# A change to a kernel

A Trainium2 kernel in Tile. Each change is traced through the code before it is run; then its result is given, and at the end why.

## The inputs

From the reference program:

~~~python
D_MODEL = 1024
BATCH = 1
SEQ = 2048
DEPTH = 1
DEC_BATCH = 1
DEC_SEQ = 2048
PAST_LEN = 128
N_MEM = 256
HEAD_DIM = 64
D_HYENA = 512
D_CONF = 256
D_XATTN = 256
N_XHEADS = D_XATTN // HEAD_DIM
D_MIX = D_HYENA + D_CONF + D_XATTN
SHORT_K = 3
CONF_K = 31
FILT_BANDS = 16
FILT_EMB = 1 + 2 * FILT_BANDS
FILT_HIDDEN = 64
DECAY_TARGET = 1e-2
FAST_DECAY_PCT = 0.3
SLOW_DECAY_PCT = 1.5
EPS = 1e-6
P_HY_U = 3 * D_HYENA
P_HY_G = D_HYENA
P_CF_GLU = 2 * D_CONF
P_CF_G = D_CONF
P_XA_Q = D_XATTN
P_XA_G = D_XATTN
D_IN = P_HY_U + P_HY_G + P_CF_GLU + P_CF_G + P_XA_Q + P_XA_G
SPLITS = (P_HY_U,
          P_HY_U + P_HY_G,
          P_HY_U + P_HY_G + P_CF_GLU,
          P_HY_U + P_HY_G + P_CF_GLU + P_CF_G,
          P_HY_U + P_HY_G + P_CF_GLU + P_CF_G + P_XA_Q)
kernel_name = "hybrid_hyena_conformer_memattn_encoder"
_drawn_inputs = setup_inputs
def setup_inputs(seed: int = 0) -> dict:
    key = jax.random.key(seed)
    ks = iter(jax.random.split(key, 40))
    def nrm(shape, scale):
        return jax.random.normal(next(ks), shape, jnp.float32) * scale
    def gain(shape):
        return 1.0 + nrm(shape, 0.02)
    return {
        "x_prompt": nrm((BATCH, SEQ, D_MODEL), 1.0),
        "x_sample": nrm((DEC_BATCH, DEC_SEQ, D_MODEL), 1.0),
        "mem_prompt": nrm((BATCH, N_MEM, D_MODEL), 1.0),
        "mem_sample": nrm((DEC_BATCH, N_MEM, D_MODEL), 1.0),
        "norm_g": gain((DEPTH, D_MODEL)),
        "mem_norm_g": gain((DEPTH, D_MODEL)),
        "w_in": nrm((DEPTH, D_MODEL, D_IN), D_MODEL ** -0.5),
        "hy_short_w": nrm((DEPTH, SHORT_K, P_HY_U), SHORT_K ** -0.5),
        "hy_short_b": nrm((DEPTH, P_HY_U), 0.01),
        "hy_f_w1": nrm((DEPTH, FILT_EMB, FILT_HIDDEN), FILT_EMB ** -0.5),
        "hy_f_b1": nrm((DEPTH, FILT_HIDDEN), 0.1),
        "hy_f_fr1": 1.0 + nrm((DEPTH, FILT_HIDDEN), 0.05),
        "hy_f_w2": nrm((DEPTH, FILT_HIDDEN, FILT_HIDDEN), FILT_HIDDEN ** -0.5),
        "hy_f_b2": nrm((DEPTH, FILT_HIDDEN), 0.1),
        "hy_f_fr2": 1.0 + nrm((DEPTH, FILT_HIDDEN), 0.05),
        "hy_f_w3": nrm((DEPTH, FILT_HIDDEN, FILT_HIDDEN), FILT_HIDDEN ** -0.5),
        "hy_f_b3": nrm((DEPTH, FILT_HIDDEN), 0.1),
        "hy_f_fr3": 1.0 + nrm((DEPTH, FILT_HIDDEN), 0.05),
        "hy_f_w4": nrm((DEPTH, FILT_HIDDEN, 2 * D_HYENA), 0.03 * FILT_HIDDEN ** -0.5),
        "hy_skip": nrm((DEPTH, D_HYENA), 0.1),
        "cf_dw_w": nrm((DEPTH, CONF_K, D_CONF), CONF_K ** -0.5),
        "cf_dw_b": nrm((DEPTH, D_CONF), 0.01),
        "cf_ln_g": gain((DEPTH, D_CONF)),
        "cf_ln_b": nrm((DEPTH, D_CONF), 0.01),
        "xa_w_kv": nrm((DEPTH, D_MODEL, 2 * D_XATTN), D_MODEL ** -0.5),
        "w_out": nrm((DEPTH, D_MIX, D_MODEL), D_MIX ** -0.5),
        "final_g": gain((D_MODEL,)),
    }
def setup_inputs(seed=0):
    import zlib
    import numpy as np
    out = dict(_drawn_inputs(seed))
    spreads = {}
    factors = {'norm_g': 8.0,
     'mem_norm_g': 64.0,
     'hy_short_b': 25.333,
     'hy_f_b1': 3.551,
     'hy_f_fr1': 8.0,
     'hy_f_fr2': 8.0,
     'hy_f_fr3': 8.0,
     'cf_dw_b': 64.0,
     'cf_ln_g': 64.0,
     'cf_ln_b': 64.0,
     'final_g': 7.837}
    for name, (base, spread) in spreads.items():
        noise = np.random.default_rng([zlib.crc32(name.encode()), seed]).standard_normal(out[name].shape)
        drawn = base * np.exp(spread * noise) if base else spread * noise
        out[name] = __import__('jax').numpy.asarray(drawn.astype(out[name].dtype))
    for name, factor in factors.items():
        out[name] = (out[name] * factor).astype(out[name].dtype)
    return out
~~~

## The kernel

This version passes the check below. Parts that the changes do not touch are left out, as marked.

~~~python
import math
from collections import deque
from contextlib import ExitStack
import numpy as np
import concourse.bass as bass
import concourse.tile as tile
from concourse import mybir
from concourse._compat import with_exitstack
F32 = mybir.dt.float32
F32R = mybir.dt.float32r
BF16 = mybir.dt.bfloat16
AF = mybir.ActivationFunctionType
ALU = mybir.AluOpType
AX = mybir.AxisListType
P = 128
L = 2048
D = 1024
KC = D // P
NB = 4
TB = 512
EPS = 1e-6
CK = 31
CH = CK // 2
MAGIC = 12582912.0
C1, C2, C3 = 6.28125, 0.0019350051879882812, 3.0199159819e-07
PI_SAFE = 3.1415925
COL_X0, COL_X1, COL_V, COL_ZH = 0, 512, 1024, 1536
COL_CV, COL_CG, COL_ZC, COL_Q, COL_ZX = 2048, 2304, 2560, 2816, 3072
def _tables():
# ... lines 30 to 47 left out
    k1 = np.arange(64)
    phi = 2 * np.pi * ((m[:32, :, None] * k1[None, None, :]) % 4096) / 4096
    c, sn = np.cos(phi), np.sin(phi)
    t1 = np.zeros((2, 2, 32, 32, 2, 2, 64))
# ... lines 52 to 56 left out
    ct, st = c.transpose(2, 1, 0) / 4096, sn.transpose(2, 1, 0) / 4096
    t4[0, :, :, 0], t4[1, :, :, 0] = ct, -st
    t4[0, :, :, 1], t4[1, :, :, 1] = st, ct
    kk = np.arange(32)
    ph = 2 * np.pi * ((m[:, :, None] * kk[None, None, :]) % 4096) / 4096
    tf = np.zeros((2, 64, 32, 2, 2, 32))
    for q in range(2):
        tf[q, :, :, q, 0], tf[q, :, :, q, 1] = np.cos(ph)[:, q::2], -np.sin(ph)[:, q::2]
        tf[q, :, :, q, 1, 0] = ((-1.0) ** n1)[:, None]
    psi = 2 * np.pi * ((n2[:, None] * n2[None, :]) % 64) / 64
    cp, sp = np.cos(psi), np.sin(psi)
    def s2(cc, ss):
        return np.block([[cc, -ss], [ss, cc]])
    def s3(cc, ss):
        return np.block([[cc, ss], [-ss, cc]])
    cpr, spr = cp[:, ::-1], sp[:, ::-1]
    kz = s2(cp, sp)
    kz[64:] = 0
    th = 2 * np.pi * n2[:, None] / 128
    kh = np.zeros((128, 128))
    kh[64:, :64] = np.cos(th) * cp - np.sin(th) * sp
    kh[64:, 64:] = -np.cos(th) * sp - np.sin(th) * cp
    stab = np.stack([s2(cp, sp), s2(cpr, spr), s3(cp.T, sp.T), s3(cpr.T, spr.T), kz, kh], axis=1)
    out = {
        "zt": zt.reshape(66, L), "negt": negt, "delta": np.tile(deltas[None], (128, 1)),
        "t1": t1.reshape(128, 32, 256), "t4": t4.reshape(128, 64, 64), "tf": tf.reshape(128, 32, 128),
        "stab": stab, "ident": np.eye(128),
    }
    return {k: np.ascontiguousarray(v, dtype=f32) for k, v in out.items()}
@with_exitstack
def kernel_body(ctx: ExitStack, tc: tile.TileContext, a: dict):
    nc = tc.nc
    LEAD, BR, FR, PF = 8, 7, 1.0, 0
    AQ = 22
    NBT, F5, F2, ML, LP, HB = 6, 2, 3, 0, 1, 4
    PS = bass.MemoryType.PSUM
    xs = (a["x_prompt"], a["x_sample"])
    mems = (a["mem_prompt"], a["mem_sample"])
    outs = (a["y0"], a["y1"])
    dram = ctx.enter_context(tc.tile_pool(name="dram", bufs=1, space=bass.MemoryType.DRAM))
    HD = [[dram.tile([P, L + 2 * CH], F32, name=f"hd{g}{c}") for c in range(2)] for g in range(2)]
    SZ = [[dram.tile([P, L], F32, name=f"sz{g}{c}") for c in range(2)] for g in range(2)]
    QS = [[dram.tile([2, 64, 2, L], F32R, name=f"qs{g}{c}") for c in range(2)] for g in range(2)]
    ZX = [[dram.tile([P, L], F32, name=f"zx{g}{c}") for c in range(2)] for g in range(2)]
    KB = [dram.tile([P, 2048], F32R, name=f"kb{g}") for g in range(2)]
    VT = [dram.tile([P, 1536], F32R, name=f"vt{g}") for g in range(2)]
    YN = [[dram.tile([P, L], F32, name=f"yn{g}{c}") for c in range(2)] for g in range(2)]
    UU = dram.tile([32, 4, P, 2, 2, 32], F32, name="uu")
    GG = dram.tile([32, 4, P, 2, 64], F32, name="gg")
    XF = dram.tile([64, 2, 33, 512], F32, name="xf")
    X1 = dram.tile([64, 2, 65, 512], F32, name="x1d")
    AA = dram.tile([64, 2, 65, 512], F32, name="aa")
    const = ctx.enter_context(tc.tile_pool(name="const", bufs=1))
    tiny = ctx.enter_context(tc.tile_pool(reuse_waits="tile", name="tiny", bufs=4))
    ident = const.tile([P, P], F32, name="ident")
    va = const.tile([P, 70], F32, name="va")
    vb = const.tile([P, 68], F32, name="vb")
    nc.gpsimd.dma_start(ident, a["ident"])
    nc.gpsimd.dma_start(va, a["va"])
    ones = const.tile([P, P], F32R, name="ones")
    one = const.tile([P, 1], F32, name="one")
    nc.gpsimd.memset(one, 1.0 / 256)
    nc.scalar.copy(ones, one.broadcast_to([P, P]))
    wf = const.tile([P, 384], F32, name="wf")
    dk = const.tile([P, TB + 32], F32, name="dk")
    eps = const.tile([P, 1], F32, name="eps")
    nc.gpsimd.memset(eps, EPS)
    mhalf = const.tile([P, 1], F32, name="mhalf")
    nc.gpsimd.memset(mhalf, -0.5)
    cnt = [0]
    def nm(s):
        cnt[0] += 1
        return f"{s}_{cnt[0]}"
    def psum(c, **tags):
        pools = {t: c.enter_context(tc.tile_pool(reuse_waits="tile", name=nm("ps" + t), bufs=b, space=PS)) for t, b in tags.items()}
        def mk(t):
            return lambda: pools[t].tile([P, TB], F32, tag=t, name=nm(t))
        return [mk(t) for t in tags]
    bgq, fq = deque(), deque()
    def bg(n, q=bgq):
        for _ in range(min(n, len(q))):
            q.popleft()()
    def split(hi, lo, src, sub_eng=None):
        nc.scalar.copy(hi, src)
        (sub_eng or nc.gpsimd).tensor_tensor(lo, src, hi.bitcast(F32), op=ALU.subtract)
    def rstd_of(src, junk):
        ss = tiny.tile([P, 1], F32, tag="ss", name=nm("ss"))
        nc.scalar.activation(junk, src, AF.Square, accum_out=ss)
        nc.vector.tensor_scalar(ss, ss, 1.0 / D, EPS, op0=ALU.mult, op1=ALU.add)
        nc.gpsimd.tensor_tensor(ss, ss, mhalf, op=ALU.pow)
        return ss
    def parts(tp, u):
        for s in range(2):
            r, ro = slice(64 * s, 64 * s + 64), slice(64 - 64 * s, 128 - 64 * s)
            nc.scalar.copy(u[s][r, :], tp[r, :])
            nc.vector.tensor_tensor(u[s][ro, :], tp[r, :], u[s][r, :].bitcast(F32), op=ALU.subtract)
    with ExitStack() as c1:
        pj, tr, ms = psum(c1, pj=2, tr=2, ms=4)
        xtp = c1.enter_context(tc.tile_pool(reuse_waits="tile", name="xtp", bufs=4))
        bigp = c1.enter_context(tc.tile_pool(reuse_waits="tile", name="bigp", bufs=3))
        wp = c1.enter_context(tc.tile_pool(reuse_waits="tile", name="wp", bufs=8))
        smp = c1.enter_context(tc.tile_pool(reuse_waits="tile", name="smp", bufs=6))
        bgp = c1.enter_context(tc.tile_pool(reuse_waits="tile", name="bgp", bufs=2))
        def big(n=2048, dt=F32):
            return bigp.tile([P, n], dt, tag="big", name=nm("big"))
        def sm(n=TB, dt=F32):
            return smp.tile([P, n], dt, tag="sm", name=nm("sm"))
        def bt(n=TB, dt=F32):
            return bgp.tile([P, n], dt, tag="bg", name=nm("bg"), bufs=NBT)
        def ft(n=TB):
            return bgp.tile([P, n], F32, tag=f"f{n}", name=nm("f"), bufs=F5 if n == TB else F2)
        def cf_background(g):
            def start(st, b, c):
                hb = bt(TB + 2 * CH)
                nc.sync.dma_start(hb, HD[g][c][:, b * TB:b * TB + TB + 2 * CH])
                acc = bt()
                nc.gpsimd.tensor_scalar(acc, hb[:, 0:TB], vb[:, c:c + 1], vb[:, 62 + c:63 + c],
                                        op0=ALU.mult, op1=ALU.add)
                st["h", c], st["a", c] = hb, acc
            def tap(st, c, k):
                nc.vector.scalar_tensor_tensor(
                    st["a", c], st["h", c][:, k:k + TB], vb[:, 2 * k + c:2 * k + c + 1], st["a", c],
                    op0=ALU.mult, op1=ALU.add)
            def mean(src, tmp):
                mp, hi, lo = ms(), bt(TB, F32R), bt(TB, F32R)
                nc.gpsimd.tensor_tensor(tmp, src[0], src[1], op=ALU.add)
                split(hi, lo, tmp)
                nc.tensor.matmul(mp, ones, hi, start=True, stop=False)
                nc.tensor.matmul(mp, ones, lo, start=False, stop=True)
                return mp
            def center(st):
                mp = mean([st["a", c] for c in range(2)], st["h", 0][:, 0:TB])
                for c in range(2):
                    nc.vector.tensor_tensor(st["a", c], st["a", c], mp, op=ALU.subtract)
            def var(st):
                for c in range(2):
                    st["q", c] = st["h", c][:, 0:TB]
                    nc.scalar.activation(st["q", c], st["a", c], AF.Square)
                vp = mean([st["q", c] for c in range(2)], st["q", 1])
                nc.scalar.activation(st["q", 0], vp, AF.Sqrt, bias=eps)
            def norm(st):
                nc.vector.reciprocal(st["q", 0], st["q", 0])
            def fin(st, c):
                acc = st["a", c]
                nc.gpsimd.tensor_tensor(acc, acc, st["q", 0], op=ALU.mult)
                nc.scalar.activation(acc, acc, AF.Silu, bias=vb[:, 66 + c:67 + c], scale=vb[:, 64 + c:65 + c])
            def outp(st, b, c):
                z = st["q", 1 - c]
                nc.sync.dma_start(z, SZ[g][c][:, b * TB:(b + 1) * TB])
                acc = st["a", c]
                nc.gpsimd.tensor_tensor(acc, acc, z, op=ALU.mult)
                nc.sync.dma_start(YN[g][c][:, b * TB:(b + 1) * TB], acc)
            for b in range(NB):
                st = {}
                for c in range(2):
                    bgq.append(lambda st=st, b=b, c=c: start(st, b, c))
                for k in range(1, CK):
                    for c in range(2):
                        bgq.append(lambda st=st, c=c, k=k: tap(st, c, k))
                for f in (center, var, norm):
                    bgq.append(lambda st=st, f=f: f(st))
                bgq.append(lambda st=st, b=b: (fin(st, 0), fin(st, 1)))
                bgq.append(lambda st=st, b=b: (outp(st, b, 0), outp(st, b, 1)))
        def filter_background():
            fb = big(2048, F32R)
            w4h, w4l, h2h, h2l = (fb[:, i * TB:(i + 1) * TB] for i in range(4))
            def start():
                raw = ft()
                nc.sync.dma_start(raw, a["wf"][:, 384:896])
                split(w4h, w4l, raw)
                nc.sync.dma_start(wf, a["wf"][:, 0:384])
                nc.sync.dma_start(dk[:, 0:TB], a["delta"])
                nc.sync.dma_start(dk[:, TB:TB + 32], a["negt"])
                for t in (h2h, h2l):
                    nc.scalar.activation(t, dk[:, 0:TB], AF.Copy, scale=0.0)
            fw = (wf[0:66, 0:128], wf[:, 128:256], wf[:, 256:384])
            W = 256
            def mlp(st, b, ly):
                if ly == 0:
                    st["h"] = ft(W)
                    nc.sync.dma_start(st["h"][0:66, :], a["zt"][:, b * W:(b + 1) * W])
                h, rows = st["h"], 66 if ly == 0 else P
                ps = ms()
                nc.tensor.matmul(ps[:, 0:W], fw[ly], h[0:rows, :], start=True, stop=True)
                y = ft(W)
                nc.vector.tensor_scalar(y, ps[:, 0:W], va[:, 64 + 2 * ly:65 + 2 * ly], va[:, 65 + 2 * ly:66 + 2 * ly],
                                        op0=ALU.add, op1=ALU.mult)
                k = h
                nc.gpsimd.tensor_scalar(k, y, 1.0 / (2 * math.pi), MAGIC, op0=ALU.mult, op1=ALU.add)
                nc.gpsimd.tensor_scalar(k, k, -MAGIC, 1.0, op0=ALU.add, op1=ALU.mult)
                for cst in (C1, C2, C3):
                    nc.vector.scalar_tensor_tensor(y, k, -cst, y, op0=ALU.mult, op1=ALU.add)
                nc.gpsimd.tensor_scalar(y, y, PI_SAFE, -PI_SAFE, op0=ALU.min, op1=ALU.max)
                if ly < 2:
                    nc.scalar.activation(y, y, AF.Sin)
                    st["h"] = y
                else:
                    nc.scalar.activation(y, y, AF.Sin)
                    for q in range(2):
                        r = slice(q * 64, (q + 1) * 64)
                        hv = [t.rearrange("p (n j) -> p n j", j=64)[r, :, q * 32:(q + 1) * 32] for t in (h2h, h2l)]
                        split(hv[0], hv[1], y[r, :].rearrange("p (n j) -> p n j", n=8))
            def taps(st, b, n):
                n2p = b * 4 + n
                if n % 2 == 0:
                    st["tf"] = ft(W)
                    nc.sync.dma_start(st["tf"], a["tf"][:, n2p:n2p + 2, :].rearrange("p n k -> p (n k)"))
                pw, hs = ms(), slice(n * P, (n + 1) * P)
                nc.tensor.matmul(pw, h2h[:, hs], w4h, start=True, stop=False)
                nc.tensor.matmul(pw, h2h[:, hs], w4l, start=False, stop=False)
                nc.tensor.matmul(pw, h2l[:, hs], w4h, start=False, stop=True)
                fl = ft()
                nc.scalar.activation(fl, dk[:, 0:TB], AF.Exp, scale=dk[:, TB + n2p:TB + n2p + 1])
                nc.vector.tensor_tensor(fl, pw, fl, op=ALU.mult)
                if n2p == 0:
                    sk = ft()
                    nc.sync.dma_start(sk[0:1, 0:TB], a["hy_skip"])
                    nc.gpsimd.memset(fl[32:33, :], 0.0)
                    nc.vector.tensor_tensor(fl[0:1, :], fl[0:1, :], sk[0:1, 0:TB], op=ALU.add)
                px = ms()
                nc.tensor.matmul(px, st["tf"][:, (n % 2) * P:(n % 2 + 1) * P], fl, start=True, stop=True)
                nc.scalar.copy(fl, px)
                nc.sync.dma_start(XF[2 * n2p:2 * n2p + 2, :, 0:32, :].rearrange("n r k c -> (n r) k c"), fl)
            fq.append(start)
            for b in range(8):
                st = {}
                for ly in range(3):
                    fq.append(lambda st=st, b=b, ly=ly: mlp(st, b, ly))
                for n in range(4):
                    fq.append(lambda st=st, b=b, n=n: taps(st, b, n))
        xt = {}
        def normed(xb, src, rows_, g0):
            sq, ss = [], tiny.tile([P, 2], F32, tag="ss2", name=nm("ss"))
            acc = tiny.tile([P, 4], F32, tag="ss4", name=nm("acc"))
            for j in range(4):
                sq.append(bt())
                nc.sync.dma_start(sq[j], rows_[j // 2 * P:(j // 2 + 1) * P, j % 2 * TB:(j % 2 + 1) * TB])
                nc.scalar.activation(sq[j], sq[j], AF.Square, accum_out=acc[:, j:j + 1])
            for k in range(0, KC, 4):
                nc.sync.dma_start(xb[:, k:k + 4, :], src[:, k:k + 4, :])
            nc.vector.tensor_tensor(ss, acc[:, 0:4:2], acc[:, 1:4:2], op=ALU.add)
            nc.vector.tensor_scalar(ss, ss, 1.0 / D / 65536, EPS / 65536, op0=ALU.mult, op1=ALU.add)
            nc.gpsimd.tensor_tensor(ss, ss, mhalf.broadcast_to([P, 2]), op=ALU.pow)
            r = ms()[:, 0:256]
            for t in range(2):
                dg = sq[0][:, t * P:(t + 1) * P]
                nc.vector.tensor_scalar(dg, ident, ss[:, t:t + 1], None, op0=ALU.mult)
                nc.tensor.matmul(r[:, t * P:(t + 1) * P], ones.bitcast(F32), dg, start=True, stop=True)
            for k in range(KC):
                nc.vector.scalar_tensor_tensor(xb[:, k, :], xb[:, k, :], va[:, g0 + k:g0 + k + 1], r,
                                               op0=ALU.mult, op1=ALU.mult)
        def load_x(g, tb, mid=None):
            xn = []
            for h in range(2):
                if h and mid:
                    mid()
                xn.append(big().rearrange("p (k t) -> p k t", k=KC))
                normed(xn[h], a["xt"][g, tb, h], xs[g][0, tb * TB + h * 256:tb * TB + (h + 1) * 256, :], 0)
            return xn
        def build_xt(tb, xn):
            xh = xtp.tile([P, KC, TB], F32R, tag="xh", name=nm("xh"))
            xl = xtp.tile([P, KC, TB], F32R, tag="xl", name=nm("xl"))
            for h in range(2):
                hs = slice(h * 256, (h + 1) * 256)
                for k in range(0, KC, 4):
                    ks = slice(k, k + 4)
                    nc.scalar.copy(xh[:, ks, hs], xn[h][:, ks, :])
                    (nc.gpsimd if k < LP else nc.vector).tensor_tensor(
                        xl[:, ks, hs], xn[h][:, ks, :], xh[:, ks, hs].bitcast(F32), op=ALU.subtract)
            xt[tb] = (xh, xl)
        def load_w(col, first=False):
            r = []
            for h in range(2):
                raw = sm()
                nc.sync.dma_start(raw, a["win"][col // P, :, h * 512:(h + 1) * 512])
                for q in range(2):
                    hi = wp.tile([P, 256], F32R, tag="whi", name=nm("whi"))
                    lo = wp.tile([P, 256], F32R, tag="wlo", name=nm("wlo"))
                    split(hi, lo, raw[:, q * 256:(q + 1) * 256], sub_eng=nc.vector if first and q else None)
                    r.append((hi, lo))
            return r
        def proj(w, tb, n=TB):
            ps = pj()
            xh, xl = xt[tb]
            for t0 in range(0, TB, n):
                ts_ = slice(t0, t0 + n)
                for k in range(KC):
                    hi, lo = (t[:, (k % 2) * P:(k % 2 + 1) * P] for t in w[k // 2])
                    nc.tensor.matmul(ps[:, ts_], hi, xh[:, k, ts_], start=k == 0, stop=False)
                    nc.tensor.matmul(ps[:, ts_], hi, xl[:, k, ts_], start=False, stop=False)
                    nc.tensor.matmul(ps[:, ts_], lo, xh[:, k, ts_], start=False, stop=k == KC - 1)
            return ps
        LAG = 64
        def hy_conv(st, ps, ch, tb, dst=None):
            pt = sm(578)
            if tb == 0:
# ... lines 353 to 369 left out
        def scatter(pm, tok, n):
            return pm.rearrange("p (b a) -> p a b", a=32)[:, tok // 64:(tok + n) // 64, :]
        def rows(ap):
            return ap.rearrange("p (a b) -> p a b", b=64)
        def perm_out(pm, dst, ch, g):
            nc.sync.dma_start(dst[:, ch, :, g, :].rearrange("n c t -> c n t"), pm.rearrange("p (n t) -> p n t", t=64))
        def gate(u, tb, cv):
            out, o, e = cv
            v = scatter(u, tb * TB - LAG + o, e - o)
            nc.gpsimd.tensor_tensor(v, v, out, op=ALU.mult)
        def hy_u(g, i):
            st = {}
            def x1(tb, ps):
                if tb == 0:
                    st["u"] = big()
                hy_conv(st, ps, 4 + i, tb, st["u"])
            def v(tb, ps):
                gate(st["u"], tb, hy_conv(st, ps, 8 + i, tb))
                if tb == NB - 1:
                    for s in range(2):
                        nc.sync.dma_start(UU[:, i, :, s, g, :].rearrange("n c t -> c n t"),
                                          st["u"].rearrange("p (n s t) -> p n s t", s=2, t=32)[:, :, s, :])
            return [(COL_X1 + i * P, x1), (COL_V + i * P, v)]
        def hy_g(g, i):
            st = {}
            def z(tb, ps):
                if tb == 0:
                    st["u"] = big()
                nc.scalar.activation(scatter(st["u"], tb * TB, TB), rows(ps), AF.Silu)
            def x0(tb, ps):
                gate(st["u"], tb, hy_conv(st, ps, i, tb))
                if tb == NB - 1:
                    perm_out(st["u"], GG, i, g)
            return [(COL_ZH + i * P, z), (COL_X0 + i * P, x0)]
        def cf(g, i, small):
            st = {}
            def gt(tb, ps):
                if tb == 0:
                    zt = sm(CH)
                    nc.gpsimd.memset(zt, 0.0)
                    nc.sync.dma_start(HD[g][i][:, 0:CH], zt)
                    nc.sync.dma_start(HD[g][i][:, L + CH:L + 2 * CH], zt)
                    if not small:
                        st["s"] = big()
                st[tb] = sm() if small else st["s"][:, tb * TB:(tb + 1) * TB]
                nc.scalar.activation(st[tb], ps, AF.Sigmoid)
            def cv(tb, ps):
                nc.vector.tensor_tensor(st[tb], ps, st[tb], op=ALU.mult)
                if small:
                    nc.sync.dma_start(HD[g][i][:, CH + tb * TB:CH + (tb + 1) * TB], st[tb])
                elif tb % 2:
                    ds_ = slice((tb - 1) * TB, (tb + 1) * TB)
                    nc.sync.dma_start(HD[g][i][:, CH + (tb - 1) * TB:CH + (tb + 1) * TB], st["s"][:, ds_])
            return [(COL_CG + i * P, gt), (COL_CV + i * P, cv)]
        def silu_out(dst, col):
            def f(tb, ps):
                z = sm()
                nc.scalar.activation(z, ps, AF.Silu)
                nc.sync.dma_start(dst[:, tb * TB:(tb + 1) * TB], z)
            return (col, f)
        def xa_q(g, i):
            def f(tb, ps):
                qh, ql = sm(TB, F32R), sm(TB, F32R)
                nc.scalar.activation(qh, ps, AF.Copy, scale=0.125)
                nc.vector.scalar_tensor_tensor(ql, ps, 0.125, qh.bitcast(F32), op0=ALU.mult, op1=ALU.subtract)
                for j, q in enumerate((qh, ql)):
                    nc.sync.dma_start(QS[g][i][j, :, :, tb * TB:(tb + 1) * TB].rearrange("r h t -> h r t").bitcast(F32),
                                      q.bitcast(F32))
            return (COL_Q + i * P, f)
        def kv_background():
            st = {}
            def norm(g):
                st["m", g] = big().rearrange("p (k t) -> p k t", k=KC)
                normed(st["m", g], a["mt"][g], mems[g][0], 8)
                st["p", g] = ms(), ms()
            def fetch(k):
                raw, wh, wl = sm(), bt(TB, F32R), bt(TB, F32R)
                nc.sync.dma_start(raw, a["xa_w_kv"][0, k * P:(k + 1) * P, :])
                split(wh, wl, raw)
                st["w", k] = wh, wl
            def accum(k):
                wh, wl = st["w", k]
                for g in range(2):
                    m = sm(TB, F32R)
                    mh, ml = m[:, 0:256], m[:, 256:512]
                    split(mh, ml, st["m", g][:, k, :], sub_eng=nc.vector)
                    for s, ps in enumerate(st["p", g]):
                        ss = slice(s * P, (s + 1) * P)
                        for j, (m_, w_) in enumerate(((mh, wh), (mh, wl), (ml, wh))):
                            nc.tensor.matmul(ps, m_[:, ss], w_, start=k == 0 and j == 0, stop=k == KC - 1 and j == 2)
            def store(g):
                kv = bt()
                vt = big(1536, F32R)
                vv = vt.rearrange("p (i j m x c) -> p i j m x c", i=2, j=2, m=2, x=3)
                nc.gpsimd.memset(vt.bitcast(F32), 0.0)
                for s, ps in enumerate(st["p", g]):
                    ss = slice(s * 256, (s + 1) * 256)
                    nc.scalar.copy(kv[:, ss], ps[:, 0:256])
                    split(vv[:, :, 0, s, 0:3:2, :], vv[:, :, 1, s, 0:3:2, :],
                          ps[:, 256:512].rearrange("p (i h c) -> p i h c", i=2, h=2), sub_eng=nc.vector)
                nc.sync.dma_start(VT[g].bitcast(F32), vt.bitcast(F32))
                pk = tr()
                for i in range(2):
                    for s in range(2):
                        nc.tensor.transpose(pk[:, i * 256 + s * P:i * 256 + (s + 1) * P],
                                            kv[:, s * 256 + i * P:s * 256 + (i + 1) * P], ident)
                kt = big(2048, F32R)
                kb = kt.rearrange("p (h q m) -> p h q m", h=4, q=2)
                for h in range(4):
                    r = slice(64 * (h % 2), 64 * (h % 2) + 64)
                    ro = slice(64 - 64 * (h % 2), 128 - 64 * (h % 2))
                    src = pk[r, (h // 2) * 256:(h // 2 + 1) * 256]
                    nc.scalar.copy(kb[r, h, 0, :], src)
                    nc.scalar.copy(kb[ro, h, 0, :], src)
                    nc.vector.tensor_tensor(kb[0:64, h, 1, :], src, kb[r, h, 0, :].bitcast(F32), op=ALU.subtract)
                    nc.gpsimd.memset(kb[64:128, h, 1, :].bitcast(F32), 0.0)
                nc.sync.dma_start(KB[g].bitcast(F32), kt.bitcast(F32))
            bgq.append(lambda: norm(0))
            bgq.append(lambda: (norm(1), fetch(0)))
            for k in range(KC):
                bgq.append(lambda k=k: (fetch(k + 1) if k < KC - 1 else None, accum(k)))
            for g in range(2):
                bgq.append(lambda g=g: store(g))
        def a_background():
            st = [{} for _ in range(LEAD)]
            def load(n):
                st[n]["u"] = bt().rearrange("p (k t) -> p k t", k=4)
                nc.sync.dma_start(st[n]["u"], UU[n].rearrange("k c s g t -> c k (s g t)"))
                t1, tt = ft(256), bt(TB, F32R)
                nc.sync.dma_start(t1, a["t1"][:, n, :])
                st[n]["t"] = tt[:, 0:256], tt[:, 256:512]
                split(*st[n]["t"], t1)
            def trans(n):
                tp = tr()
                for k in range(4):
                    nc.tensor.transpose(tp[:, k * P:(k + 1) * P], st[n]["u"][:, k, :], ident)
                st[n]["x"] = bt(TB, F32R), bt(TB, F32R)
                parts(tp, st[n]["x"])
            def mult(n, s):
                px, xo = ms(), ft()
                for j, t in enumerate(st[n]["t"]):
                    nc.tensor.matmul(px, t[:, s * P:(s + 1) * P], st[n]["x"][s], start=j == 0, stop=j == 1)
                (nc.scalar.copy if s else nc.vector.tensor_copy)(xo, px)
                nc.sync.dma_start(X1[2 * n + s, :, 0:64, :], xo)
            bgq.append(lambda: load(0))
            for n in range(LEAD):
                bgq.append(lambda n=n: (trans(n), load(n + 1) if n + 1 < LEAD else None))
                for s in range(2):
                    bgq.append(lambda n=n, s=s: mult(n, s))
        QUEUE = {(0, 0): [kv_background], (0, 4): [lambda: cf_background(0)], (1, 0): [filter_background],
                 (1, 4): [lambda: cf_background(1)],
                 (1, AQ): [a_background]}
        due = [0.0, 0.0]
        def background(rate, frate):
            for j, (r, q) in enumerate(((rate, bgq), (frate, fq))):
                due[j] += r
                bg(int(due[j]), q)
                due[j] -= int(due[j])
        seq = []
        for g in range(2):
            ch = [cf(g, 0, g == 0)] if g == 0 else [[c] for c in cf(g, 0, False)]
            ch += [[c] for c in cf(g, 1, False)]
            ch += [[silu_out(SZ[g][i], COL_ZC + i * P)] for i in range(2)]
            ch += [[c] for i in range(4) for c in hy_u(g, i)]
            ch += [[c] for i in range(4) for c in hy_g(g, i)]
            xa = [c for i in range(2) for c in (silu_out(ZX[g][i], COL_ZX + i * P), xa_q(g, i))]
            ch += [[xa[0]], [xa[1]], xa[2:4]] if g == 0 else [[c] for c in xa]
            seq += [(g, n, cs) for n, cs in enumerate(ch)]
        ready = {}
        def prefetch(idx):
            if idx < len(seq) and idx not in ready:
                ready[idx] = [load_w(col, idx == 0) for col, _ in seq[idx][2]]
        xn = load_x(0, 0, lambda: prefetch(0))
        n = 0
        for idx, (g, n_, cs) in enumerate(seq):
            if n_ == 0:
                n = 0
            if True:
                first, last = idx == 0, g == 0 and (idx + 1 == len(seq) or seq[idx + 1][0] == 1)
                prefetch(idx)
                ws = ready.pop(idx)
                if first:
                    nc.scalar.dma_start(vb, a["vb"])
                    build_xt(0, xn)
                    xn = load_x(0, 1)
                for tb in range(NB):
                    if first and tb > 0:
                        build_xt(tb, xn)
                        xn = load_x(0, tb + 1) if tb < NB - 1 else None
                    for w, (_, f) in zip(ws, cs):
                        f(tb, proj(w, tb, 256 if first and tb < HB else TB))
                    if last:
                        build_xt(tb, xn)
                        xn = load_x(1, tb + 1) if tb < NB - 1 else None
                    else:
                        background(BR * len(cs), FR)
                    if tb == 2 and not last and g == 0 and idx + 2 < len(seq) and seq[idx + 2][0] == 1:
                        xn = load_x(1, 0)
                    if tb == PF:
                        prefetch(idx + 1)
                n += len(cs)
                for f in QUEUE.get((g, n - 1 if g else n - 2), ()):
                    f()
        bg(len(fq), fq)
        bg(len(bgq))
    wop = ctx.enter_context(tc.tile_pool(reuse_waits="tile", name="wop", bufs=1))
    wo = [[wop.tile([P, D], F32R, name=f"wo{j}{k}") for k in range(KC)] for j in range(2)]
    woh, wol = wo
    ynp = wop.tile([P, 4, 2, L], F32, name="ynp")
    with ExitStack() as c2:
        ms, tr, pa, po_ = psum(c2, ms=2, tr=3, pa=2, po=1)
        sp = c2.enter_context(tc.tile_pool(reuse_waits="tile", name="sp2", bufs=2))
        def tl_(tag, bufs, n=TB, dt=F32):
            return sp.tile([P, n], dt, tag=tag, name=nm(tag), bufs=bufs)
        def t_in():
            return tl_("in", 10)
        def t_out():
            return tl_("o", 5)
        kvs = {}
        def load_kv(g):
            kt, vt = ((woh[0:2], (woh[3], wol[4])), (wol[0:2], wol[2:4]))[g]
            for i in range(2):
                nc.gpsimd.dma_start(kt[i], KB[g][:, i * 1024:(i + 1) * 1024])
                nc.gpsimd.dma_start(vt[i][:, 0:768], VT[g][:, i * 768:(i + 1) * 768])
            kvs[g] = ([t.rearrange("p (h q m) -> p h q m", h=2, q=2) for t in kt],
                      [t[:, 0:768].rearrange("p (j m c) -> p j m c", j=2, m=2) for t in vt])
        qn = [0]
        def queries(g, i, tb):
            qt = (woh[2], wol[5])[qn[0] % 2]
            qn[0] += 1
            nc.gpsimd.dma_start(qt.rearrange("p (h t) -> p h t", h=2),
                                QS[g][i][:, :, :, tb * TB:(tb + 1) * TB].rearrange("q r h t -> (q r) h t"))
            return qt
        pn = [0]
        pts = ((wol[6], wol[7]), (woh[4], woh[5]), (woh[6], woh[7]), (wol[0], wol[1]), (wol[2], wol[3]))
        def attention(g, i, tb, qy):
# ... lines 606 to 610 left out
            for u in range(2):
                pth, ptl = (x.rearrange("p (k t) -> p k t", k=4) for x in pts[pn[0] % (5 if pn[0] < 10 else 3)])
                pn[0] += 1
                for t in range(2):
                    sc = ms()
                    for h in range(2):
                        q0 = h * TB + u * 256 + t * P
                        for j in range(2):
                            nc.tensor.matmul(sc[:, h * 256:(h + 1) * 256], qt[:, q0:q0 + P], kb[i][:, h, j, :],
                                             start=j == 0, stop=j == 1)
                    mx = tiny.tile([P, 2], F32, tag="mx", name=nm("mx"))
                    se = tiny.tile([P, 2], F32, tag="se", name=nm("se"))
                    nc.vector.tensor_reduce(mx, sc.rearrange("p (h m) -> p h m", h=2), axis=AX.X, op=ALU.max,
                                            negate=True)
                    e = ynp[:, en // 2, en % 2, (2 * u + t) * TB:(2 * u + t + 1) * TB]
                    for h in range(2):
                        nc.scalar.activation(e[:, h * 256:(h + 1) * 256], sc[:, h * 256:(h + 1) * 256], AF.Exp,
                                             bias=mx[:, h:h + 1], accum_out=se[:, h:h + 1])
                    nc.vector.reciprocal(se, se)
                    ev = e.rearrange("p (h m) -> p h m", h=2)
                    nc.gpsimd.tensor_tensor(ev, ev, se.unsqueeze(2).broadcast_to([P, 2, 256]), op=ALU.mult)
                    tp = tr()
                    for k in range(4):
# ... lines 634 to 637 left out
                for n in range(12):
                    h, m, j = n // 6, n // 3 % 2, n % 3
                    nc.tensor.matmul(o[:, u * 256:(u + 1) * 256], vt[i][:, j // 2, m, 64 * h:64 * h + P],
                                     (pth, ptl, pth)[j][:, 2 * h + m, :], start=n == 0, stop=n == 11)
            nc.vector.tensor_tensor(ynp[:, 2 + i, g, tb * TB:(tb + 1) * TB], o, y, op=ALU.mult)
            if tb == NB - 1:
                nc.sync.dma_start(ynp[:, en // 2, en % 2, :], YN[en % 2][en // 2])
        def stage_a(n):
            u4 = t_in().rearrange("p (k t) -> p k t", k=4)
            (nc.gpsimd if n < LEAD + 2 else nc.sync).dma_start(u4, UU[n].rearrange("k c s g t -> c k (s g t)"))
            t1 = tl_("t1", 4, 256)
            (nc.gpsimd if n < LEAD + 2 else nc.sync).dma_start(t1, a["t1"][:, n, :])
            th, tl = tl_("th", 2, 256, F32R), tl_("tl", 2, 256, F32R)
            split(th, tl, t1)
            tp = tr()
            for k in range(4):
                nc.tensor.transpose(tp[:, k * P:(k + 1) * P], u4[:, k, :], ident)
            x = tl_("k0", 3, TB, F32R), tl_("k1", 3, TB, F32R)
            parts(tp, x)
            for s in range(2):
                ss = slice(s * P, (s + 1) * P)
                px = pa()
                nc.tensor.matmul(px, th[:, ss], x[s], start=True, stop=False)
                nc.tensor.matmul(px, tl[:, ss], x[s], start=False, stop=True)
                xo = tl_("us", 4)
                (nc.scalar.copy if s else nc.vector.tensor_copy)(xo, px)
                nc.scalar.dma_start(X1[2 * n + s, :, 0:64, :], xo)
# ... lines 665 to 677 left out
        def spectrum(x, t):
            pk = ms()
            nc.tensor.matmul(pk, stab[:, t, :], x, start=True, stop=True)
            kr, ki = tl_("k0", 3), tl_("k1", 3)
            nc.vector.tensor_copy(kr[0:64, :], pk[0:64, :])
            nc.vector.tensor_copy(kr[64:128, :], pk[0:64, :])
            nc.scalar.activation(ki[0:64, :], pk[64:128, :], AF.Copy, scale=-1.0)
            nc.vector.tensor_copy(ki[64:128, :], pk[64:128, :])
            return kr, ki
        def rows2(d, k, n):
            return d[:, :, k:k + n, :].rearrange("n r k c -> r n (k c)")
        def wo_load(k):
            for h in range(2):
                raw, hs = t_in(), slice(h * TB, (h + 1) * TB)
                nc.sync.dma_start(raw, a["w_out"][0, k * P:(k + 1) * P, hs])
                split(woh[k][:, hs], wol[k][:, hs], raw)
        def fetch(d, k):
            x = t_in()
            nc.sync.dma_start(x, rows2(d, k, 1))
            return x
        blocks = [(g, i, tb) for g in range(2) for i in range(2) for tb in range(NB)]
        def more_b(k):
            nonlocal nb
            for _ in range(k):
                if nb < 33:
                    stage_b(nb)
                    nb += 1
        def more_a(k):
            nonlocal na
            for _ in range(k):
                if na < 32:
                    stage_a(na)
                    na += 1
        stab = sp.tile([P, 6, P], F32, name="stab", bufs=1)
# ... lines 712 to 740 left out
    with ExitStack() as c3:
        ms, tr = psum(c3, ms=5, tr=3)
        sp = c3.enter_context(tc.tile_pool(reuse_waits="tile", name="sp3", bufs=2))
        fg = sp.tile([P, D], F32, name="fg", bufs=1)
        nc.sync.dma_start(fg, a["final_g"].rearrange("(o d) -> o d", o=1).broadcast_to([P, D]))
        ynv = ynp.rearrange("p c g (n1 n2) -> p (c g) n2 n1", n2=64)
        def tokens(x, g, n):
            return x[0, :, :].rearrange("(n1 n2) d -> n2 n1 d", n2=64)[2 * n:2 * n + 2]
        for n in range(32):
            g4 = sp.tile([P, 4, P], F32, tag="g4", name=nm("g4"))
            nc.sync.dma_start(g4, GG[n].rearrange("k c g t -> c k (g t)"))
            t4 = sp.tile([P, 2, 64], F32, tag="t4", name=nm("t4"))
            nc.sync.dma_start(t4, a["t4"][:, 2 * n:2 * n + 2, :])
            at = sp.tile([P, 2, TB], F32, tag="at", name=nm("at"))
            for s in range(2):
                nc.sync.dma_start(at[:, s, :], AA[2 * n + s, :, 0:64, :])
            xr = sp.tile([P, D], F32, tag="xr", name=nm("xr"), bufs=3)
            for g in range(2):
                nc.sync.dma_start(xr[g * 64:(g + 1) * 64, :], tokens(xs[g], g, n))
            yc = tr().rearrange("p (k g s t) -> p k g s t", k=4, g=2, s=2)
            for k in range(4):
                for s in range(2):
                    nc.tensor.matmul(yc[:, k, :, s, :], at[:, s, k * P:(k + 1) * P], t4[:, s, :], start=True, stop=True)
            mf = sp.tile([P, TB], F32, tag="mf", name=nm("mf"))
            nc.vector.tensor_tensor(mf, yc.rearrange("p k g s t -> p (k g s t)"), g4.rearrange("p k t -> p (k t)"),
                                    op=ALU.mult)
            mh = sp.tile([P, 8, P], F32R, tag="mh", name=nm("mh"))
            ml = sp.tile([P, 8, P], F32R, tag="ml", name=nm("ml"))
# ... lines 769 to 772 left out
            for h in range(2):
                po = ms()
                hs = slice(h * 512, (h + 1) * 512)
                for i, k in enumerate((4, 5, 6, 7, 0, 1, 2, 3)):
                    nc.tensor.matmul(po, mh[:, k, :], woh[k][:, hs], start=i == 0, stop=False)
                    nc.tensor.matmul(po, mh[:, k, :], wol[k][:, hs], start=False, stop=False)
                    nc.tensor.matmul(po, ml[:, k, :], woh[k][:, hs], start=False, stop=i == 7)
                nc.vector.tensor_tensor(xr[:, hs], xr[:, hs], po, op=ALU.add)
            junk = sp.tile([P, D], BF16, tag="junk", name=nm("junk"))
            rs = rstd_of(xr, junk)
            nc.vector.scalar_tensor_tensor(xr, xr, rs, fg, op0=ALU.mult, op1=ALU.mult)
            for g in range(2):
                nc.scalar.dma_start(tokens(outs[g], g, n), xr[g * 64:(g + 1) * 64, :])
def _layout(a):
    def cols(v):
        return v.reshape(-1, P).T
    def twice(v):
        return np.concatenate([v.reshape(64, 1)] * 2, axis=0)
    va = [cols(a[k]) for k in ("norm_g", "mem_norm_g", "hy_short_w", "hy_short_b")]
# ... lines 792 to 794 left out
    for h in range(2):
# ... lines 796 to 799 left out
        wf[r, 384:896] = a["hy_f_w4"][0][:, h * 512:(h + 1) * 512]
    win = a["w_in"][0].reshape(KC, P, -1, P).transpose(2, 1, 0, 3).reshape(-1, P, D)
    xt = np.stack([a[k][0].reshape(NB, 2, 256, KC, P).transpose(0, 1, 4, 3, 2) for k in ("x_prompt", "x_sample")])
    mt = np.stack([a[k][0].reshape(256, KC, P).transpose(2, 1, 0) for k in ("mem_prompt", "mem_sample")])
    return {"xt": xt, "mt": mt, "va": np.concatenate(va, axis=1), "vb": np.concatenate(vb, axis=1), "wf": wf, "win": win}
_INS = ["x_prompt", "x_sample", "mem_prompt", "mem_sample", "hy_skip", "xa_w_kv", "w_out", "final_g"]
def kernel(**inputs):
# ... lines 807 to 810 left out
    for name, v in [(n, inputs[n]) for n in _INS] + list(_tables().items()) + list(_layout(inputs).items()):
        v = np.ascontiguousarray(v)
        arrays[f"in_{name}_dram"] = v
        aps[name] = nc.dram_tensor(f"in_{name}_dram", v.shape, mybir.dt.from_np(v.dtype), kind="ExternalInput").ap()
    for i in range(2):
        aps[f"y{i}"] = nc.dram_tensor(f"out_{i}_dram", (1, L, D), F32, kind="ExternalOutput").ap()
# ... lines 817 to 821 left out
~~~

## The check

Each version is built for the chip and then run in the instruction-level simulator with its race detector on. The run must end, and the outputs must be finite and agree with the reference within bounds. A version can fail by a data race, a semaphore race, a deadlock, NaN or inf, wrong values, a read of memory that it has not written, or a refusal by the build. The simulator fills memory that was never written with NaN and refuses most reads of bytes that still belong to an earlier tile. Tile gives a tile its slot at its first write; tiles of one tag take their slots in the order in which the code first writes them, while other ready work may be reordered; a deadlock over slots is found when the kernel is built.

## Change 1, to the kernel above

~~~diff
--- before.py
+++ after.py
@@ -87,7 +87,7 @@
 def kernel_body(ctx: ExitStack, tc: tile.TileContext, a: dict):
     nc = tc.nc
     LEAD, BR, FR, PF = 8, 7, 1.0, 0
-    AQ = 22
+    AQ, FQ, AR = 15, 16, 2.0
     NBT, F5, F2, ML, LP, HB = 6, 2, 3, 0, 1, 4
     PS = bass.MemoryType.PSUM
     xs = (a["x_prompt"], a["x_sample"])
@@ -107,7 +107,7 @@
     X1 = dram.tile([64, 2, 65, 512], F32, name="x1d")
     AA = dram.tile([64, 2, 65, 512], F32, name="aa")
     const = ctx.enter_context(tc.tile_pool(name="const", bufs=1))
-    tiny = ctx.enter_context(tc.tile_pool(reuse_waits="tile", name="tiny", bufs=4))
+    tiny = ctx.enter_context(tc.tile_pool(reuse_waits="tile", name="tiny", bufs=2))
     ident = const.tile([P, P], F32, name="ident")
     va = const.tile([P, 70], F32, name="va")
     vb = const.tile([P, 68], F32, name="vb")
@@ -132,15 +132,20 @@
         def mk(t):
             return lambda: pools[t].tile([P, TB], F32, tag=t, name=nm(t))
         return [mk(t) for t in tags]
-    bgq, fq = deque(), deque()
-    def bg(n, q=bgq):
-        for _ in range(min(n, len(q))):
-            q.popleft()()
+    bgq = deque()
+    def task(f, per_block=BR):
+        bgq.append((1.0 / per_block, f))
+    def bg(blocks):
+        while bgq and blocks >= bgq[0][0]:
+            w, f = bgq.popleft()
+            blocks -= w
+            f()
+        return blocks if bgq else 0.0
     def split(hi, lo, src, sub_eng=None):
         nc.scalar.copy(hi, src)
         (sub_eng or nc.gpsimd).tensor_tensor(lo, src, hi.bitcast(F32), op=ALU.subtract)
-    def rstd_of(src, junk):
-        ss = tiny.tile([P, 1], F32, tag="ss", name=nm("ss"))
+    def rstd_of(pool, src, junk):
+        ss = pool.tile([P, 1], F32, tag="ss", name=nm("ss"))
         nc.scalar.activation(junk, src, AF.Square, accum_out=ss)
         nc.vector.tensor_scalar(ss, ss, 1.0 / D, EPS, op0=ALU.mult, op1=ALU.add)
         nc.gpsimd.tensor_tensor(ss, ss, mhalf, op=ALU.pow)
@@ -164,7 +169,7 @@
         def bt(n=TB, dt=F32):
             return bgp.tile([P, n], dt, tag="bg", name=nm("bg"), bufs=NBT)
         def ft(n=TB):
-            return bgp.tile([P, n], F32, tag=f"f{n}", name=nm("f"), bufs=F5 if n == TB else F2)
+            return bt(n)
         def cf_background(g):
             def start(st, b, c):
                 hb = bt(TB + 2 * CH)
@@ -209,16 +214,16 @@
             for b in range(NB):
                 st = {}
                 for c in range(2):
-                    bgq.append(lambda st=st, b=b, c=c: start(st, b, c))
+                    task(lambda st=st, b=b, c=c: start(st, b, c))
                 for k in range(1, CK):
                     for c in range(2):
-                        bgq.append(lambda st=st, c=c, k=k: tap(st, c, k))
+                        task(lambda st=st, c=c, k=k: tap(st, c, k))
                 for f in (center, var, norm):
-                    bgq.append(lambda st=st, f=f: f(st))
-                bgq.append(lambda st=st, b=b: (fin(st, 0), fin(st, 1)))
-                bgq.append(lambda st=st, b=b: (outp(st, b, 0), outp(st, b, 1)))
+                    task(lambda st=st, f=f: f(st))
+                task(lambda st=st, b=b: (fin(st, 0), fin(st, 1)))
+                task(lambda st=st, b=b: (outp(st, b, 0), outp(st, b, 1)))
         def filter_background():
-            fb = big(2048, F32R)
+            fb = bgp.tile([P, 4 * TB], F32R, name="fb", bufs=1)
             w4h, w4l, h2h, h2l = (fb[:, i * TB:(i + 1) * TB] for i in range(4))
             def start():
                 raw = ft()
@@ -277,13 +282,15 @@
                 nc.tensor.matmul(px, st["tf"][:, (n % 2) * P:(n % 2 + 1) * P], fl, start=True, stop=True)
                 nc.scalar.copy(fl, px)
                 nc.sync.dma_start(XF[2 * n2p:2 * n2p + 2, :, 0:32, :].rearrange("n r k c -> (n r) k c"), fl)
-            fq.append(start)
+            task(start, FR)
+            st = [{} for _ in range(9)]
+            for ly in range(3):
+                task(lambda ly=ly: mlp(st[0], 0, ly), FR)
             for b in range(8):
-                st = {}
-                for ly in range(3):
-                    fq.append(lambda st=st, b=b, ly=ly: mlp(st, b, ly))
                 for n in range(4):
-                    fq.append(lambda st=st, b=b, n=n: taps(st, b, n))
+                    task(lambda b=b, n=n: taps(st[b], b, n), FR)
+                    if b < 7 and n in (0, 1, 3):
+                        task(lambda b=b, n=n: mlp(st[b + 1], b + 1, min(n, 2)), FR)
         xt = {}
         def normed(xb, src, rows_, g0):
             sq, ss = [], tiny.tile([P, 2], F32, tag="ss2", name=nm("ss"))
@@ -484,12 +491,12 @@
                     nc.vector.tensor_tensor(kb[0:64, h, 1, :], src, kb[r, h, 0, :].bitcast(F32), op=ALU.subtract)
                     nc.gpsimd.memset(kb[64:128, h, 1, :].bitcast(F32), 0.0)
                 nc.sync.dma_start(KB[g].bitcast(F32), kt.bitcast(F32))
-            bgq.append(lambda: norm(0))
-            bgq.append(lambda: (norm(1), fetch(0)))
+            task(lambda: norm(0))
+            task(lambda: (norm(1), fetch(0)))
             for k in range(KC):
-                bgq.append(lambda k=k: (fetch(k + 1) if k < KC - 1 else None, accum(k)))
+                task(lambda k=k: (fetch(k + 1) if k < KC - 1 else None, accum(k)))
             for g in range(2):
-                bgq.append(lambda g=g: store(g))
+                task(lambda g=g: store(g))
         def a_background():
             st = [{} for _ in range(LEAD)]
             def load(n):
@@ -511,20 +518,14 @@
                     nc.tensor.matmul(px, t[:, s * P:(s + 1) * P], st[n]["x"][s], start=j == 0, stop=j == 1)
                 (nc.scalar.copy if s else nc.vector.tensor_copy)(xo, px)
                 nc.sync.dma_start(X1[2 * n + s, :, 0:64, :], xo)
-            bgq.append(lambda: load(0))
+            task(lambda: load(0), AR)
             for n in range(LEAD):
-                bgq.append(lambda n=n: (trans(n), load(n + 1) if n + 1 < LEAD else None))
+                task(lambda n=n: (trans(n), load(n + 1) if n + 1 < LEAD else None), AR)
                 for s in range(2):
-                    bgq.append(lambda n=n, s=s: mult(n, s))
-        QUEUE = {(0, 0): [kv_background], (0, 4): [lambda: cf_background(0)], (1, 0): [filter_background],
+                    task(lambda n=n, s=s: mult(n, s), AR)
+        QUEUE = {(0, 0): [kv_background], (0, 4): [lambda: cf_background(0)], (0, FQ): [filter_background],
                  (1, 4): [lambda: cf_background(1)],
                  (1, AQ): [a_background]}
-        due = [0.0, 0.0]
-        def background(rate, frate):
-            for j, (r, q) in enumerate(((rate, bgq), (frate, fq))):
-                due[j] += r
-                bg(int(due[j]), q)
-                due[j] -= int(due[j])
         seq = []
         for g in range(2):
             ch = [cf(g, 0, g == 0)] if g == 0 else [[c] for c in cf(g, 0, False)]
@@ -535,7 +536,7 @@
             xa = [c for i in range(2) for c in (silu_out(ZX[g][i], COL_ZX + i * P), xa_q(g, i))]
             ch += [[xa[0]], [xa[1]], xa[2:4]] if g == 0 else [[c] for c in xa]
             seq += [(g, n, cs) for n, cs in enumerate(ch)]
-        ready = {}
+        ready, due = {}, 0.0
         def prefetch(idx):
             if idx < len(seq) and idx not in ready:
                 ready[idx] = [load_w(col, idx == 0) for col, _ in seq[idx][2]]
@@ -562,7 +563,7 @@
                         build_xt(tb, xn)
                         xn = load_x(1, tb + 1) if tb < NB - 1 else None
                     else:
-                        background(BR * len(cs), FR)
+                        due = bg(due + len(cs))
                     if tb == 2 and not last and g == 0 and idx + 2 < len(seq) and seq[idx + 2][0] == 1:
                         xn = load_x(1, 0)
                     if tb == PF:
@@ -570,8 +571,7 @@
                 n += len(cs)
                 for f in QUEUE.get((g, n - 1 if g else n - 2), ()):
                     f()
-        bg(len(fq), fq)
-        bg(len(bgq))
+        bg(math.inf)
     wop = ctx.enter_context(tc.tile_pool(reuse_waits="tile", name="wop", bufs=1))
     wo = [[wop.tile([P, D], F32R, name=f"wo{j}{k}") for k in range(KC)] for j in range(2)]
     woh, wol = wo
@@ -618,8 +618,8 @@
                         for j in range(2):
                             nc.tensor.matmul(sc[:, h * 256:(h + 1) * 256], qt[:, q0:q0 + P], kb[i][:, h, j, :],
                                              start=j == 0, stop=j == 1)
-                    mx = tiny.tile([P, 2], F32, tag="mx", name=nm("mx"))
-                    se = tiny.tile([P, 2], F32, tag="se", name=nm("se"))
+                    mx = tl_("mx", 4, 2)
+                    se = tl_("se", 4, 2)
                     nc.vector.tensor_reduce(mx, sc.rearrange("p (h m) -> p h m", h=2), axis=AX.X, op=ALU.max,
                                             negate=True)
                     e = ynp[:, en // 2, en % 2, (2 * u + t) * TB:(2 * u + t + 1) * TB]
@@ -779,7 +779,7 @@
                     nc.tensor.matmul(po, ml[:, k, :], woh[k][:, hs], start=False, stop=i == 7)
                 nc.vector.tensor_tensor(xr[:, hs], xr[:, hs], po, op=ALU.add)
             junk = sp.tile([P, D], BF16, tag="junk", name=nm("junk"))
-            rs = rstd_of(xr, junk)
+            rs = rstd_of(sp, xr, junk)
             nc.vector.scalar_tensor_tensor(xr, xr, rs, fg, op0=ALU.mult, op1=ALU.mult)
             for g in range(2):
                 nc.scalar.dma_start(tokens(outs[g], g, n), xr[g * 64:(g + 1) * 64, :])
~~~

### Trace

1. The diff in order.
- Constants: `AQ` 22 to 15; new `FQ = 16`, `AR = 2.0`.
- `tiny`: bufs 4 to 2.
- `bgq`/`fq` become one weighted deque, with `task` and a new `bg`; `rstd_of` takes a pool.
- `ft` now returns `bt(n)`, so tags f512 and f256 vanish into tag "bg" (6 slots).
- cf tasks go through `task`. `fb` moves from tag "big" to its own tag in `bgp`, 8192 bytes.
- Filter tasks are re-ordered: layers 0 and 1 of block b+1 sit between the taps of block b, layer 2 after them.
- kv and a tasks go through `task`; the filter queues at (0,16).
- `due` becomes a float; the final drain is `bg(math.inf)`.
- `mx`, `se` move to `tl_` with 4 slots of 2 columns; `ss` moves to the third phase's `sp`.

2. Names. `task` uses `BR`, set before it. `due` is assigned in `ready, due = {}, 0.0` and updated in the loop of the same function, so it is no unbound closure variable. `bg(math.inf)`: inf minus a weight stays inf, so the deque empties. `tl_` is defined before `attention`. In the last phase `sp` is rebound to "sp3" before `rstd_of(sp, xr, junk)`. The filter's list `st` is read by lambdas, while `mlp` and `taps` have their own parameter `st`. Each name is bound before use.

3. Space in the projection phase, in bytes per partition.
- xtp: 2 tags x 4 x 16384 = 131072.
- bigp: 3 x 8192 = 24576.
- wp: 2 x 8 x 1024 = 16384.
- smp: `sm(578)` is 2312, at 32-byte rounding 2336, x 6 = 14016.
- "bg": (512+30) x 4 = 2168, rounded to 2176, x 6 = 13056.
- fb: 8192.
- const: 512+288+288+512+32+1536+2176+32+32 = 5408.
- tiny: ss2 and ss4, 2 x 2 x 32 = 128.
The total is 212832. The Trainium skill's SBUF page leaves about 208 KiB (224 less 16), which is 212992. It fits within that rounding, with next to nothing to spare. Before: minus 8192, plus 4096 and 3072 for f512 and f256, plus 512 for tiny, giving 212320. The reduction of `tiny` is what makes room. hy_conv is partly left out; a hidden extra tag would already have been in the old sum, so only growth of 512 bytes is at stake.

4. Does the shared "bg" tag run out in the filter? `start` takes raw, freed by `split`. `mlp` ly 0 takes h and y; k is h, dead after the three multiply-adds, and y stays as `st["h"]`. First trip, taps(0,0): tf, fl, sk, three live. Then mlp(1,0): tf, h, y, three. taps(0,1): tf, y, fl. mlp(1,1): old y and new y. taps(0,2): h, tf, fl. taps(0,3), then mlp(1,2): two. Middle and last blocks repeat this, and b=7 adds no mlp. The peak of 3 is well inside 6.

5. Can foreground `normed` meet held filter tiles? It takes sq[0..3]; sq[1..3] are dead after their Square, sq[0] lives until dg. It needs two slots. The held filter tiles are tf and h, at most two, so four of six are needed at minimum. That holds if a free slot is taken rather than a fixed rotation. The cf code decides this: h0, a0, h1, a1 are held while `center` takes hi, lo and `var` takes hi, lo again; a rotation over 6 would stop on h0 in the passing version, so free slots are used.

6. Do cf and the filter hold tiles at once? There is one deque, emptied in order. cf(0) is 4 x 67 = 268 tasks, 268/7 = 38.3 blocks, from n = 6 to about n = 16. The filter is appended at n-2 = 16, n = 18, and even a late cf would finish first. The filter has 1+3+32+21 = 57 tasks at one block each. From n = 18 to 24 about 24 run; the last chunk of g=0 runs none but calls `load_x(1, ...)`, covered in step 5. The other 33 end near n = 8 in g=1. cf(1), queued at n = 5, follows, to about n = 18. The a tasks follow that. Groups never interleave.

7. a_background on 6 slots. load(0): u, t1, tt. trans(n): u, tt, x0, x1, four. load(n+1): u(n) has had its transposes, so tt, x0, x1, u', t1', tt' is exactly 6. mult(n,0) takes xo: t1' was last read by the split in load, traced earlier, so tt, x0, x1, u', tt', xo is 6. mult(n,1): x0 is free. trans(n+1): after mult(n,1) the old tt and x1 are free; u', tt', x0', x1' plus pending xo fit. n = 7 has no load. Each needed release depends on instructions traced before. No foreground `normed` remains in g=1 by then.

8. Does the earlier AQ read `UU` before it is written? For g=1, six chunks precede hy_u and eight are hy_u, so n = 14 ends the last write. The key is n-1 = 15, so n = 16. Both g halves of `UU` are issued earlier; Tile orders the DRAM read after them.

9. Filter data hazards. `mlp` ly 2 of b+1 overwrites h2h, h2l; it is appended after taps(b,3) in the n == 3 arm, so all taps of b read the old values. `min(n, 2)` gives 0, 1, 2 for n = 0, 1, 3. At b = 0 the three layers run before taps(0,0). The zero halves come from `start`. tf is written at n even and read at n odd through the same `st[b]`. XF rows are the same as before.
A 66-row h is read only at `h[0:rows, :]`, then fully overwritten as k. No unwritten bytes are read.

10. PSUM. The filter holds no `ms` tile across tasks; taps uses pw then px, mlp one, and `normed` needs one of four. kv holds all four `ms` tiles, but it is 12 tasks drained within two blocks after n = 2, when no load_x runs. Unchanged banks.

11. Small pools. ss2, ss4 with two slots: each `normed` finishes with its pair before the next. `mx`, `se` in 4 slots die inside one t iteration. `ss` in "sp3" has two slots and is taken once per n. `big` loses a long holder, so its pressure falls.

12. Weighing. No fault was met. The riskiest access is `xo` of mult(n,0) in tag "bg", the sixth live tile, closed by `split(*st[n]["t"], t1)`, which frees t1 before it. The space sum is tight but within the limit. The forecast is a pass, with the remaining doubt on the space and on the left-out lines.

Verdict before the run: it passes the check (chance of passing: 83 in 100).

### Result

The version passed the check.

## Why change 1 passed

A near version deadlocked:

~~~text
DeadlockException: Deadlock detected!
Tile bg_1055_7021 (needed by I-7024, InstTensorTensor from kernel.py::141) is waiting for a slot of tag 'bg' of pool 'bgp' (bufs=6); all of that tag's slots are held by bg_1049_6971, bg_1054_7020, bg_984_6566, bg_985_6568, bg_986_6570, bg_987_6572.
Tile ms_1582_10474 (needed by I-10475, InstMatmult from kernel.py::619) is waiting for a slot of tag 'ms' of pool 'psms_1557' (bufs=2); all of that tag's slots are held by ms_1574_10424, ms_1578_10443.
If the tiles on a line above must be live at the same time, raise bufs= for their tag or give some of them another tag.
  line 817, in kernel: with tile.TileContext(nc, schedule_with_timeline_sim=True) as tc:
~~~

From that version to this one (the hunks that bear on the fault; 4 others are left out):

~~~diff
--- before.py
+++ after.py
@@ -133,8 +133,13 @@
             return lambda: pools[t].tile([P, TB], F32, tag=t, name=nm(t))
         return [mk(t) for t in tags]
-    bgq, fq = deque(), deque()
-    def bg(n, q=bgq):
-        for _ in range(min(n, len(q))):
-            q.popleft()()
+    bgq = deque()
+    def task(f, per_block=BR):
+        bgq.append((1.0 / per_block, f))
+    def bg(blocks):
+        while bgq and blocks >= bgq[0][0]:
+            w, f = bgq.popleft()
+            blocks -= w
+            f()
+        return blocks if bgq else 0.0
     def split(hi, lo, src, sub_eng=None):
         nc.scalar.copy(hi, src)
@@ -210,12 +215,12 @@
                 st = {}
                 for c in range(2):
-                    bgq.append(lambda st=st, b=b, c=c: start(st, b, c))
+                    task(lambda st=st, b=b, c=c: start(st, b, c))
                 for k in range(1, CK):
                     for c in range(2):
-                        bgq.append(lambda st=st, c=c, k=k: tap(st, c, k))
+                        task(lambda st=st, c=c, k=k: tap(st, c, k))
                 for f in (center, var, norm):
-                    bgq.append(lambda st=st, f=f: f(st))
-                bgq.append(lambda st=st, b=b: (fin(st, 0), fin(st, 1)))
-                bgq.append(lambda st=st, b=b: (outp(st, b, 0), outp(st, b, 1)))
+                    task(lambda st=st, f=f: f(st))
+                task(lambda st=st, b=b: (fin(st, 0), fin(st, 1)))
+                task(lambda st=st, b=b: (outp(st, b, 0), outp(st, b, 1)))
         def filter_background():
             fb = bgp.tile([P, 4 * TB], F32R, name="fb", bufs=1)
@@ -278,11 +283,13 @@
                 nc.scalar.copy(fl, px)
                 nc.sync.dma_start(XF[2 * n2p:2 * n2p + 2, :, 0:32, :].rearrange("n r k c -> (n r) k c"), fl)
-            fq.append(start)
+            task(start, FR)
+            st = [{} for _ in range(9)]
+            for ly in range(3):
+                task(lambda ly=ly: mlp(st[0], 0, ly), FR)
             for b in range(8):
-                st = {}
-                for ly in range(3):
-                    fq.append(lambda st=st, b=b, ly=ly: mlp(st, b, ly))
                 for n in range(4):
-                    fq.append(lambda st=st, b=b, n=n: taps(st, b, n))
+                    task(lambda b=b, n=n: taps(st[b], b, n), FR)
+                    if b < 7 and n in (0, 1, 3):
+                        task(lambda b=b, n=n: mlp(st[b + 1], b + 1, min(n, 2)), FR)
         xt = {}
         def normed(xb, src, rows_, g0):
@@ -512,18 +519,12 @@
                 (nc.scalar.copy if s else nc.vector.tensor_copy)(xo, px)
                 nc.sync.dma_start(X1[2 * n + s, :, 0:64, :], xo)
-            bgq.append(lambda: load(0))
+            task(lambda: load(0), AR)
             for n in range(LEAD):
-                bgq.append(lambda n=n: (trans(n), load(n + 1) if n + 1 < LEAD else None))
+                task(lambda n=n: (trans(n), load(n + 1) if n + 1 < LEAD else None), AR)
                 for s in range(2):
-                    bgq.append(lambda n=n, s=s: mult(n, s))
+                    task(lambda n=n, s=s: mult(n, s), AR)
         QUEUE = {(0, 0): [kv_background], (0, 4): [lambda: cf_background(0)], (0, FQ): [filter_background],
                  (1, 4): [lambda: cf_background(1)],
                  (1, AQ): [a_background]}
-        due = [0.0, 0.0]
-        def background(rate, frate):
-            for j, (r, q) in enumerate(((rate, bgq), (frate, fq))):
-                due[j] += r
-                bg(int(due[j]), q)
-                due[j] -= int(due[j])
         seq = []
         for g in range(2):
@@ -563,5 +564,5 @@
                         xn = load_x(1, tb + 1) if tb < NB - 1 else None
                     else:
-                        background(BR * len(cs), FR)
+                        due = bg(due + len(cs))
                     if tb == 2 and not last and g == 0 and idx + 2 < len(seq) and seq[idx + 2][0] == 1:
                         xn = load_x(1, 0)
~~~

The easiest place to break is tag `bg`, which has six slots. One Conformer block holds `hb` and `acc` for both channels, four tiles, and `mean` adds `hi` and `lo`: exactly six. In this version the filter also draws from that tag, since `ft` returns `bt(n)`. One filter tile held across tasks (`st["tf"]` or `st["h"]`) is one too many.

The near version ran `bgq` and `fq` side by side through `background`. With `FQ` at 16 as in this version (the near version's line that sets it is not printed), the filter is queued at n = 18 and runs 24 of its 57 tasks before group 1. The other 33 need 8.25 more units of n, while `cf_background(1)` is queued at n = 5, so the two overlapped.

The message fits. `bg_984` to `bg_987` are likely `hb`, `acc`, `hb`, `acc`; `bg_1054` is `hi` and `bg_1055` the `lo` that `split` cannot place. `bg_1049` is likely the filter's held tile. The `ms` line is likely a consequence; the message does not show it.

Now `task` appends everything to one `bgq`, and `bg` takes only `bgq[0]`, so no task of `cf_background(1)` runs until the last filter task is traced, and the tasks of `cf_background(0)` all come before the first filter task. In the kernel before change 1, separate tags `f512` and `f256` protected the same overlap. The deciding rule, live tiles against slots of a tag, comes from the message; the counts come from the code.

On a chip. No chip run of this version is shown, and a pass in the simulator leaves that open.

The trace in hindsight. The forecast was right. Step 6 decided it: one deque emptied in order, 33 filter tasks left at group 1, ended near n = 8, with `cf(1)` after them. Step 5 supplied the four held Conformer tiles plus `hi` and `lo`. Step 12 ranked `xo` of `mult(n,0)` as riskiest; its count of six holds, but the near version broke at the place step 6 closes. Step 3 sums to 212832 against about 208 KiB and rests partly on left-out `hy_conv`; the pass settles that the space fits. It also settles step 5's reading that a free slot is taken instead of a fixed rotation, as far as this build goes.

To carry over. When two background streams are moved onto one pool tag, add the tiles each holds across its tasks at the point of greatest need, and check from the queue order whether the streams can interleave.
